# A change to a kernel

A Trainium2 kernel in raw Bass. Each change is traced through the code before it is run; then its result is given, and at the end why.

## The inputs

From the reference program:

~~~python
D_MODEL = 1024
BATCH = 1
SEQ = 512
DEPTH = 1
DEC_BATCH = 8
DEC_SEQ = 4
PAST_LEN = 4096
PAGE_SIZE = 128
HEAD_DIM = 64
Q_BLOCK = 128
NSA_HEADS = 8
NSA_KV_GROUPS = 2
NSA_HPG = NSA_HEADS // NSA_KV_GROUPS
CMP_LEN = 32
CMP_STRIDE = 16
CMP_HIDDEN = 2 * HEAD_DIM
SLC_LEN = 64
SLC_TOPN = 16
SLC_Q_BLOCK = 64
NSA_WIN = 512
FORCE_BONUS = 1.0e4
RWKV_HEADS = 8
RWKV_W = RWKV_HEADS * HEAD_DIM
R_DECAY = 64
R_ICLR = 64
R_GATE = 128
SHIFT_W = 3 * RWKV_W + R_DECAY + R_ICLR + R_GATE
GN_EPS = 64e-5
DIL_CONFIGS = ((128, 1), (512, 4), (2048, 16))
DIL_HPG = 4
DIL_HEADS = DIL_HPG * len(DIL_CONFIGS)
DIL_W = DIL_HEADS * HEAD_DIM
FF_HIDDEN = -(-8 * D_MODEL // (3 * 256)) * 256
NSA_Q = NSA_HEADS * HEAD_DIM
NSA_KV = 2 * NSA_KV_GROUPS * HEAD_DIM
NSA_GATE = 3 * NSA_HEADS
IN_SPLITS = (NSA_Q, NSA_KV, NSA_KV, NSA_KV, NSA_GATE, SHIFT_W, DIL_W, DIL_W, DIL_W, 3 * D_MODEL)
IN_W = sum(IN_SPLITS)
DEEPNORM_ALPHA = (2 * DEPTH) ** 0.25
DEEPNORM_BETA = (8 * DEPTH) ** -0.25
~~~

The reference program's inputs, by name, type and shape:

~~~text
x_prompt: float32 [1, 512, 1024]
x_sample: float32 [8, 4, 1024]
cache_nsa_cmp: float32 [1, 320, 2, 2, 128, 64]
cache_nsa_slc: float32 [1, 320, 2, 2, 128, 64]
cache_nsa_win: float32 [1, 8, 2, 2, 512, 64]
state_rwkv: float32 [1, 8, 8, 64, 64]
state_rwkv_shift: float32 [1, 8, 1, 1792]
cache_dil0: float32 [1, 8, 2, 4, 128, 64]
cache_dil1: float32 [1, 8, 2, 4, 512, 64]
cache_dil2: float32 [1, 8, 2, 4, 2048, 64]
page_table: int32 [8, 32]
c_prompt: float32 [1, 1024]
c_sample: float32 [8, 1024]
w_ada: float32 [1, 1024, 6144]
b_ada: float32 [1, 6144]
w_in: float32 [1, 1024, 8472]
phi_w1: float32 [1, 2, 32, 64, 128]
phi_pe: float32 [1, 2, 32, 64]
phi_w2: float32 [1, 2, 128, 64]
rw_mu: float32 [1, 1792]
rw_w0: float32 [1, 512]
rw_w2: float32 [1, 64, 512]
rw_a0: float32 [1, 512]
rw_a2: float32 [1, 64, 512]
rw_g2: float32 [1, 128, 512]
rw_kk: float32 [1, 512]
rw_ka: float32 [1, 512]
rw_rk: float32 [1, 8, 64]
rw_gn_g: float32 [1, 512]
rw_gn_b: float32 [1, 512]
w_br_a: float32 [1, 512, 1024]
w_br_b: float32 [1, 512, 1024]
w_br_c: float32 [1, 256, 1024]
w_o: float32 [1, 1024, 1024]
ln1_g: float32 [1, 1024]
ln1_b: float32 [1, 1024]
ln2_g: float32 [1, 1024]
ln2_b: float32 [1, 1024]
w_ffn1: float32 [1, 1024, 5632]
w_ffn2: float32 [1, 2816, 1024]
~~~

## The kernel

This version passes the check below. Parts that the changes do not touch are left out, as marked.

~~~python
import math
from contextlib import ExitStack
import numpy as np
import concourse.bass as bass
from concourse import mybir
P = 128
D = 1024
KD = D // P
SEQ = 512
DB, DT = 8, 4
NS = DB * DT
NT = SEQ + NS
HN = NT // 2
HD = 64
# ... lines 15 to 17 left out
GRP = 2
HPG = 4
# ... lines 20 to 24 left out
BIG = 1e30
DIL = ((128, 1), (512, 4), (2048, 16))
NC_P = (SEQ - 32) // 16 + 1
NC_S = (PAST + DT - 32) // 16 + 1
NBLK = PAST // 64 + 1
# ... lines 30 to 37 left out
AX = mybir.AxisListType.X
# ... lines 39 to 64 left out
def slopes(n):
    return [2.0 ** (-8.0 * (i + 1) / n) for i in range(n)]
class Chain:
    def __init__(self, eng, sem):
        self.eng, self.sem, self.n = eng, sem, 0
# ... lines 70 to 73 left out
def sem_maker(nc, ctx, phase):
# ... lines 75 to 78 left out
    def make(name):
        held.append(nc.alloc_semaphore(f"{phase}_{name}"))
# ... lines 81 to 84 left out
    return lambda name, shape, dt=F32: ctx.enter_context(nc.sbuf_tensor(f"{phase}_{name}", shape, dt))
def ps_maker(nc, ctx, phase):
    return lambda name, shape: ctx.enter_context(nc.psum_tensor(f"{phase}_{name}", shape, F32))
def conditioning(nc, a, m):
    with ExitStack() as ctx:
        sem, sb, ps = (f(nc, ctx, "ada") for f in (sem_maker, sb_maker, ps_maker))
# ... lines 91 to 95 left out
        wada = sb("wada", [P, 4, ADA_W])
# ... lines 97 to 185 left out
ADA_W = 2048
# ... lines 187 to 224 left out
    heads = [[next(p), i, p] for i, p in enumerate(programs)]
    while heads:
        first = min(heads, key=lambda x: (x[0], x[1]))
# ... lines 228 to 240 left out
        sem, sb, ps = (f(nc, ctx, "inp") for f in (sem_maker, sb_maker, ps_maker))
        self.nc, self.a, self.m = nc, a, m
        groups = [g for n in self.ORDER for g in GROUPS if TILE0[n] <= g[2] < TILE0[n] + TILES[n]]
        self.tiles = [(c + j * P, t0 + j, min(P, w - j * P)) for c, w, t0 in groups for j in range(-(-w // P))]
# ... lines 245 to 250 left out
        self.wh, self.wl = sb("wh", [P, 2, KD, P], F32R), sb("wl", [P, 2, KD, P], F32R)
# ... lines 252 to 264 left out
        self.ch = sem("ch")
    def at(self, n, k=0.0):
# ... lines 267 to 300 left out
        elif n in self.gates:
# ... lines 302 to 317 left out
        ident, acc, o = self.m["ident"], self.acc, self.o
# ... lines 319 to 418 left out
    for g, (win, _) in enumerate(DIL):
# ... lines 420 to 432 left out
        for g, (win, _) in enumerate(DIL):
# ... lines 434 to 442 left out
    for name, w, heads, rows, cut in (("dil2", 2048, 8, 1, 28), ("dil1", 512, 8, 4, 4), ("win", 512, 4, 4, 4), ("dil0", 128, 8, 16, 1)):
# ... lines 444 to 451 left out
    first, last = 15, len(proj.tiles) - 2
# ... lines 453 to 463 left out
CH = 64
# ... lines 465 to 472 left out
class Mixer:
    def __init__(self, nc, a, m, ctx, proj):
        sem, sb, ps = (f(nc, ctx, "rw") for f in (sem_maker, sb_maker, ps_maker))
# ... lines 476 to 493 left out
        self.S = sb("S", [P, 4, HD])
# ... lines 495 to 502 left out
        self.B, self.C, self.D = ps("B", [P, 2, 512]), ps("C", [P, 2, 512]), ps("D", [P, 512])
        self.uses = 0
        self.pach, self.sach, self.nach = (sem(n) for n in ("pach", "sach", "nach"))
        self.consts, self.sht, self.ch, self.free = (sem(n) for n in ("consts", "sht", "ch", "free"))
        self.pbl, self.mixed, self.squashed, self.lora, self.lorad, self.squares, self.summed, self.rooted = (
            sem(n) for n in ("pbl", "mixed", "squashed", "lora", "lorad", "squares", "summed", "rooted"))
        self.bonused, self.bsum, self.cumd, self.exps, self.final, self.turned, self.tkept = (
            sem(n) for n in ("bonused", "bsum", "cumd", "exps", "final", "turned", "tkept"))
# ... lines 511 to 513 left out
        self.s0, self.x1, self.x1k, self.osp, self.ok, self.u, self.uk, self.sd, self.sk, self.od, self.oadd, self.cch = (
            sem(n) for n in ("s0", "x1", "x1k", "osp", "ok", "u", "uk", "sd", "sk", "od", "oadd", "cch"))
        self.mean, self.cen, self.var, self.std, self.gated, self.normed, self.nch, self.back, self.fin, self.fink = (
            sem(n) for n in ("mean", "cen", "var", "std", "gated", "normed", "nch", "back", "fin", "fink"))
    at = staticmethod(lambda h: (slice((h % 2) * 64, (h % 2) * 64 + 64), h // 2))
# ... lines 519 to 737 left out
        pos, at = self.pos, self.at
        half = (slice(0, CH), slice(CH, P))
# ... lines 740 to 837 left out
        pos, at, C, S = self.pos, self.at, self.C, self.S
# ... lines 839 to 891 left out
        nc, C = self.nc, self.C
# ... lines 893 to 907 left out
    def state_vector(self, dve):
        C, S = self.C, self.S
# ... lines 910 to 992 left out
class SampleRecurrence:
    HR = HD // 2
    HH = HR // 2
    def __init__(self, nc, a, m, ot, sem, sb):
        self.a, self.out, self.ot = a, m["sample_state_out"], ot
        self.S = sb("sS", [P, self.HR, HD])
        self.tmp = sb("stmp", [P, self.HH, HD])[:, :, :]
        self.qs = sb("sq_", [P, DT, 6, HD])
        self.q = [self.qs[:, t] for t in range(DT)]
        self.vs = sb("vs", [P, DT, self.HR])
        self.sa = sb("sa", [P, self.HR])
        self.o = sb("o", [P, DT, self.HR])
        self.loaded, self.ch, self.done, self.back = (sem(s) for s in ("sloaded", "sch", "sdone", "sback"))
    def load(self, sp, part):
        st, HR = self.a["state_rwkv"][0].rearrange("b h i j -> (b h) i j"), self.HR
# ... lines 1008 to 1015 left out
    def vector(self, dve, start, pace):
# ... lines 1017 to 1020 left out
        for t in range(DT):
            r, d, k, kk, b = (self.q[t][:, j, :] for j in range(5))
            for i in range(2):
                at = start + pace * (2 * t + i)
                half = slice(i * self.HH, (i + 1) * self.HH)
# ... lines 1026 to 1060 left out
        sem, sb = (f(nc, ctx, "rws") for f in (sem_maker, sb_maker))
# ... lines 1062 to 1083 left out
class Compression:
    NSEQ = DB + 1
    NR = 6
    def __init__(self, nc, a, m, ctx):
        sem, sb, ps = (f(nc, ctx, "cmp") for f in (sem_maker, sb_maker, ps_maker))
# ... lines 1089 to 1104 left out
        first = sb("R", [P, 4, 2, 1024])
# ... lines 1106 to 1114 left out
        self.pT = ps("pT", [P, 4, 512])
# ... lines 1116 to 1151 left out
    def tensor(self, pe):
        m, pT, pH, pK, hid, w2 = self.m, self.pT, self.pH, self.pK, self.hid, self.w2
# ... lines 1154 to 1232 left out
    def scalar(self, act):
# ... lines 1234 to 1243 left out
        for w in range(len(self.steps)):
# ... lines 1245 to 1254 left out
            nc.scalar.activation(self.hid[:, w % 2, 0:nw], self.pH[:, w % 2, 0:nw], ACT.Gelu_apprx_tanh,
                                 bias=self.hc[:, c // 2:c // 2 + 1]).then_inc(self.act, 1)
    def vector(self, dve):
        m, pt = self.m, self.pt
        ch = Chain(dve, self.ix)
# ... lines 1260 to 1290 left out
                k = dve.tensor_copy(m["kcT"][gp, s, 0:NC_S], x[gp, 0:NC_S])
                if self.joint(i):
                    k = dve.tensor_copy(m["kcT"][gp, DB, 0:NC_P], x[gp, 257:257 + NC_P])
# ... lines 1294 to 1296 left out
                    k = dve.tensor_copy(m["vc"][0:n, s, h, gp], x[0:n, h * HD:(h + 1) * HD])
                if self.joint(i):
                    k = dve.tensor_copy(m["vc"][0:NC_P, DB, 0, gp], x[0:NC_P, 2 * HD:3 * HD])
# ... lines 1300 to 1313 left out
class Dilated:
    NK = 129
    PIECE = 43
    NB = 3
    def __init__(self, nc, a, m, ctx, cmp):
        sem, sb = (f(nc, ctx, "sdi") for f in (sem_maker, sb_maker))
# ... lines 1320 to 1322 left out
        self.qt = sb("qt", [NS, 768])
        self.q = sb("q", [P, 3, HD])
        self.bias = sb("bias", [P, 3, self.NK])
        self.s = sb("s", [P, 3, self.NK])
        self.st = sb("st", [P, 4, 3])
        self.tot = sb("tot", [P, 2])
        self.o = sb("o", [P, 3, 3, HD])
        self.oo = sb("oo", [P, HD])
        self.fl, self.qtr, self.qk, self.qst, self.loaded, self.sx, self.ex, self.ch, self.fin, self.ft, self.used = (
            sem(n) for n in ("fl", "qtr", "qk", "qst", "loaded", "sx", "ex", "ch", "fin", "ft", "used"))
        self.here = [sem(f"kv{i}") for i in range(self.NB)]
        keys = [[(g, 0, p) for p in range(3)] for g in range(3)]
# ... lines 1335 to 1363 left out
    def sync(self, sp):
# ... lines 1365 to 1367 left out
        sp.dma_start(self.bias[:, :, :], a["c_dbias"]).then_inc(self.loaded, 16)
        self.load(sp, 0)
        sp.wait_ge(self.qk, 2)
        sp.dma_start(a["QC"], self.qt[:, :]).then_inc(self.qst, 16)
        sp.wait_ge(self.qst, 16)
        for h in range(4):
            sp.dma_start(self.q[NS * h:NS * (h + 1), :, :],
                         a["QC"].rearrange("q (g h d) -> q g h d", g=3, h=4)[:, :, h, :]).then_inc(self.loaded, 16)
        for i in range(1, len(self.order)):
            if i >= self.NB:
                sp.wait_ge(self.used, i - self.NB + 1)
# ... lines 1379 to 1384 stand in the diff
            sp.dma_start(x["qA"][g * HD:(g + 1) * HD, :, :],
                         a["PT"][t + g * 256:t + (g + 1) * 256, 0:SEQ].rearrange("(n d) t -> d n t", d=HD)).then_inc(m["queries_in"], 16)
        sp.dma_start(x["distc"], a["c_distc"].rearrange("n p k -> p n k")).then_inc(m["keys_in"], 16)
        sp.wait_ge(self.used, last + 1)
        for i, (name, col) in enumerate((("kvs", "slc"), ("kvw", "win"))):
            t = TILE0[name] * P
            sp.dma_start(x["kA"][:, i, :], a["PT"][t:t + P, 0:SEQ]).then_inc(m["keys_in"], 16)
            c = TM_COL[col] + P
            sp.dma_start(x["vA"][:, i, :, :], a["TM"][0:SEQ, c:c + P].rearrange("(k p) c -> p k c", p=P)).then_inc(m["keys_in"], 16)
        sp.wait_ge(self.used, last + 2)
        sp.dma_start(x["dist"], a["c_dist"].rearrange("n p k -> p n k")).then_inc(m["keys_in"], 16)
    def at(self, i, k):
        return 0.5 + 1.8 * i + k
    def tensor(self, pe):
# ... lines 1399 to 1408 left out
        pe.wait_ge(cmp.ok, len(cmp.steps))
        pe.transpose(cmp.pK[0:HD, 0, 0:P], self.oo[:, :], m["ident"][:, :]).then_inc(self.ft, 1)
    def scalar(self, act):
        nc, s, st = self.nc, self.s, self.st
        for g in range(3):
            yield self.at(self.order.index((g, 0, 2)), 1.7)
            act.wait_ge(self.sx, g + 1)
            nc.scalar.activation(s[:, g, :], s[:, g, :], ACT.Exp, bias=st[:, 0, g:g + 1], accum_out=st[:, 1, g:g + 1]).then_inc(self.ex, 1)
        yield self.at(len(self.order), -0.2)
        act.wait_ge(self.sx, 4)
# ... lines 1419 to 1426 stand in the diff
        c = Chain(dve, self.ch)
        yield -2
        dve.wait_ge(self.qtr, 1)
        dve.tensor_scalar(qt[:, 0:512], cmp.pH[0:NS, 1, :], HD ** -0.5, None, ALU.mult).then_inc(self.qk, 1)
        dve.tensor_scalar(qt[:, 512:768], cmp.pK[0:NS, 1, 0:256], HD ** -0.5, None, ALU.mult).then_inc(self.qk, 1)
        n = self.PIECE
        for i, (g, v, p) in enumerate(self.order):
            x = self.kv[:, i % self.NB]
            r = slice(p * n, (p + 1) * n)
# ... lines 1436 to 1439 left out
            if v == 0:
# ... lines 1441 to 1444 left out
                if p == 2:
                    yield self.at(i, 1.6)
                    c(dve.tensor_tensor(s[:, g, :], s[:, g, :], self.bias[:, g, :], ALU.add))
                    dve.tensor_reduce(st[:, 0, g:g + 1], s[:, g, :], AX, ALU.max, negate=True).then_inc(self.sx, 1)
            else:
                dve.wait_ge(self.ex, g + 1)
# ... lines 1451 to 1455 left out
        dve.tensor_reduce(tot[:, 0:1], st[:, 0, :], AX, ALU.min).then_inc(self.sx, 1)
# ... lines 1457 to 1459 left out
        dve.wait_ge(self.ex, 4)
# ... lines 1461 to 1466 left out
        dve.scalar_tensor_tensor(oo[:, :], o[:, 2, 0, :], st[:, 2, 2:3], oo[:, :], ALU.mult, ALU.add).then_inc(self.fin, 1)
# ... lines 1468 to 1471 left out
            dve.tensor_copy(m["ocT"][r, h // 2, SEQ:NT], cmp.pK[0:HD, 0, NS * h:NS * (h + 1)])
# ... lines 1473 to 1552 left out
def merge(nc, a, m):
    BR = (("w_br_a", "oaT", 4), ("w_br_b", "obT", 4), ("w_br_c", "ocT", 2))
    NB = 10
    with ExitStack() as ctx:
        sem, sb, ps = (f(nc, ctx, "mrg") for f in (sem_maker, sb_maker, ps_maker))
        w = sb("w", [P, 3, NB, P])
        wh, wl = sb("wh", [P, 2, NB, P], F32R), sb("wl", [P, 2, NB, P], F32R)
# ... lines 1560 to 1565 left out
        xloaded, xhigh, xlow, whigh, wlow, sig, done, used, ch, out, oused, merged = (
# ... lines 1567 to 1576 left out
        with nc.Block() as block:
# ... lines 1578 to 1610 left out
            def _(act):
                def weights(i):
                    act.wait_ge(loaded[i % 3], arrived(i))
                    if i >= 2:
                        act.wait_ge(done if i < KD + 2 else out, 3 * (i - 1) if i < KD + 2 else i - KD - 1)
                    nc.scalar.activation(wh[:, i % 2, 0:chunks(i)], w[:, i % 3, 0:chunks(i)], ACT.Copy).then_inc(whigh, 1)
# ... lines 1617 to 1662 left out
            def _(dve):
                c = Chain(dve, ch)
                def weights(i):
                    dve.wait_ge(whigh, i + 1)
                    split_low(dve, wl[:, i % 2, 0:chunks(i)], w[:, i % 3, 0:chunks(i)], wh[:, i % 2, 0:chunks(i)]).then_inc(wlow, 1)
# ... lines 1668 to 1706 left out
def feed_forward(nc, a, m):
# ... lines 1708 to 1712 left out
    with ExitStack() as ctx:
        sem, sb, ps = (f(nc, ctx, "ffn") for f in (sem_maker, sb_maker, ps_maker))
        fh, fl = sb("fh", [P, NF, NT], F32R), sb("fl", [P, NF, NT], F32R)
        w, wh, wl = m["fw"], m["fwh"], m["fwl"]
# ... lines 1717 to 1720 left out
        hsplit, whigh, wsplit, done, sd, used, used2, ch = (sem(s) for s in ("hsplit", "whigh", "wsplit", "done", "sd", "used", "used2", "ch"))
# ... lines 1722 to 1736 left out
        with nc.Block() as block:
# ... lines 1738 to 1791 left out
            def _(act):
                def shift(k):
# ... lines 1794 to 1799 left out
                    nc.scalar.activation(tmps[k % 3][:, 0:SEQ], m["xT"][:, k, 0:SEQ], ACT.Identity,
                                         bias=m["modT"][:, 3 * KD + k, 0:1], scale=m["modT"][:, 4 * KD + k, 0:1]).then_inc(shifted, 1)
# ... lines 1802 to 1805 left out
                def weights(i):
                    nk = PIECES[i][3]
                    act.wait_ge(loaded[i % 3], 16 * (i // 3))
                    act.wait_ge(done, i - 2)
                    nc.scalar.activation(wh[:, i % 3, 0:nk], w[:, i % 3, 0:nk], ACT.Copy).then_inc(whigh, 1)
# ... lines 1811 to 1836 left out
            def _(dve):
# ... lines 1838 to 1840 left out
                def scale(k):
# ... lines 1842 to 1862 left out
                def split(i):
                    nk = PIECES[i][3]
                    dve.wait_ge(whigh, i - 2)
                    split_low(dve, wl[:, i % 3, 0:nk], w[:, i % 3, 0:nk], wh[:, i % 3, 0:nk]).then_inc(wsplit, 1)
# ... lines 1867 to 1888 left out
                for j, (t, h) in enumerate(work):
                    if j % 2 == 0:
                        dve.wait_ge(turned, j + 1)
                        dve.tensor_copy(ys[j][0:rows(t), :], banks[0:rows(t), j % 8, :]).then_inc(kept[0], 1)
# ... lines 1893 to 1996 stand in the diff
                            pe.wait_ge(mread, 1)
                        pe.wait_ge(wl[l % 4], 16 * (l // 4 + 1))
                        modulation_step(pe, pM[:, :], m["cT"], wada[:, l % 4, :], l % KD).then_inc(mstep, 1)
                    if i in turn_at:
# ... lines 2001 to 2109 stand in the diff
                        dve.wait_ge(mturned, n + 1)
                        c(modulation_rows(dve, m, pM[:, :], (2 + 2 * n) * KD))
                        if n:
                            c(dve.tensor_scalar(m["modT"][:, 4 * KD:5 * KD, :], m["modT"][:, 4 * KD:5 * KD, :], 1.0, None, ALU.add))
# ... lines 2114 to 2131 stand in the diff
    HALVES = ((0, 33), (33, NBLK))
    with ExitStack() as ctx:
        sem, sb, ps = (f(nc, ctx, "sna") for f in (sem_maker, sb_maker, ps_maker))
        K = sb("K", [P, 6, 2048])
        V = sb("V", [P, 6, 2048])
        KT = sb("KT", [P, 8, 512])
        qd = sb("qd", [P, 2, HPG, NS])
        QD = sb("QD", [P, DB, 32])
        QX = sb("QX", [P, DB, 2, GRP, 32])
# ... lines 2141 to 2152 left out
        score = sb("score", [P, 2, NBLK])
# ... lines 2154 to 2172 left out
        at = NBLK * NBLK + 33 * NBLK
# ... lines 2174 to 2178 left out
        pS = ps("pS", [P, 2, 512])
# ... lines 2180 to 2182 left out
        pO = ps("pO", [P, 512])
        lq_, lc, ln_, lt, lv, zero, built, kt, kk, su, sx, new, nadd = (sem(x) for x in (
# ... lines 2185 to 2188 left out
        mx, ex, tr, tk, pv, od, nt, nk, fin, ft, ch = (sem(x) for x in ("mx", "ex", "tr", "tk", "pv", "od", "nt", "nk", "fin", "ft", "ch"))
# ... lines 2190 to 2202 left out
        with nc.Block() as block:
# ... lines 2204 to 2234 left out
            def _(pool):
# ... lines 2236 to 2242 left out
                def keys(item):
                    if item in (4, 5):
                        pool.wait_ge(kt, 4 * (item - 3))
                    elif item >= 6:
                        pool.wait_ge(kt, last_turn(item - 6))
                    gather(K[:, slot_of(item)], 0, item, kg[slot_of(item)])
                def values(j):
                    dst, done, _ = value_home(j)
                    if j < 4:
                        pool.wait_ge(rk, 2)
                    elif j < 6:
                        pool.wait_ge(wpv, 2)
                    elif j < 8:
                        pool.wait_ge(kt, last_turn(j + 4))
                    elif j < 12:
                        pool.wait_ge(pv, 4)
                    elif j < 14:
                        pool.wait_ge(pv, 8)
                    else:
                        pool.wait_ge(kt, last_turn(j - 2))
                    gather(dst, 2, j, done)
# ... lines 2264 to 2283 left out
            def output(copy, i):
                f, g, n = i // 8, i // 4 % 2, i % 4
                r = slice((n % 2) * HD, (n % 2) * HD + HD)
                src = pK[g * HD:(g + 1) * HD, f, 0:P].rearrange("p (b g q n) -> p g n b q", b=4, g=2, q=DT)[:, g, n]
                copy(m["oaT"][r, 2 * g + n // 2, SEQ + 16 * f:SEQ + 16 * f + 16].rearrange("p (b q) -> p b q", q=DT), src)
            @block.tensor
            def _(pe):
                ident = m["ident"]
                def turn(k):
# ... lines 2293 to 2296 left out
                    else:
                        item = (k - 8) // 16 * 4 + b
# ... lines 2299 to 2315 left out
                def units():
# ... lines 2317 to 2392 left out
                def selected():
# ... lines 2394 to 2404 left out
                    def values(f, t):
                        n = 8 * f + t
                        pe.wait_ge(tk, n + 1)
                        if t == 0:
                            pe.wait_ge(wod if f == 0 else od, 2 if f == 0 else 1)
                        h, lq = t // 4, t % 4
                        homes = [value_home(8 * f + 4 * h + b) for b in range(4)]
                        for _, done, count in homes:
                            pe.wait_ge(done, count)
                        for j in range(4):
                            l = 4 * lq + 2 * (j % 2) + j // 2
                            for b in range(4):
                                v = homes[b][0].rearrange("p (g x) -> p g x", g=GRP)[:, :, l * HD:(l + 1) * HD]
                                i = pe.matmul(pO[32 * b:32 * b + 32, 256 + f * P:256 + (f + 1) * P], pp[:, n % 2, j * P + 32 * b:j * P + 32 * b + 32], v,
                                              start=(t == 0 and j == 0), stop=False)
                        i.then_inc(pv, 1)
# ... lines 2421 to 2444 left out
            def _(act):
                def units():
# ... lines 2447 to 2498 left out
            def _(dve):
                c = Chain(dve, ch)
                def first():
# ... lines 2502 to 2591 left out
                def selected():
                    late = []
                    for j in range(16):
# ... lines 2595 to 2601 left out
                        dve.sem_inc(sx, 1)
                def masked():
                    for f in range(2):
                        for w in range(8):
# ... lines 2606 to 2609 left out
                            dve.wait_ge(sx, 3 + 8 * f + w)
# ... lines 2611 to 2617 left out
                        dve.tensor_reduce(sst[:, f, 0:1], smax[:, f, :], AX, ALU.max, negate=True).then_inc(mx, 1)
                def last():
                    for f in range(2):
                        yield 72.5 if f == 0 else 96
                        dve.wait_ge(ex, 4 * f + 4)
# ... lines 2623 to 2628 left out
                weave(first(), window(), selected(), masked(), last())
                dve.wait_ge(ft, 1)
                for i in range(8):
                    output(dve.tensor_copy, i)
def build(nc, a):
    with ExitStack() as ctx:
        def sb(name, shape, dt=F32):
            return ctx.enter_context(nc.sbuf_tensor(name, shape, dt))
        m = {
            "ident": sb("ident", [P, P]), "headones": sb("headones", [P, P]),
# ... lines 2639 to 2644 stand in the diff
            m[name] = ctx.enter_context(nc.semaphore(name))
        with ExitStack() as mixer:
            m["obT"] = mixer.enter_context(nc.sbuf_tensor("obT", [P, 4, NT], F32))
            with ExitStack() as first:
                for name in ("hh", "hl"):
                    m[name] = first.enter_context(nc.sbuf_tensor(name, [P, KD, NT], F32R))
                for phase in FIRST:
                    phase(nc, a, m)
            for name, chunks in (("oaT", 4), ("ocT", 2)):
# ... lines 2654 to 2665 left out
            m["fw"] = mixer.enter_context(nc.sbuf_tensor("fw", [P, 3, KD, P], F32))
# ... lines 2667 to 2678 left out
def constants():
    c = {}
    c["ident"] = np.eye(P, dtype=np.float32)
    c["headones"] = np.kron(np.eye(2), np.ones((HD, HD))).astype(np.float32)
    c["reset"] = np.tile((np.arange(SEQ) % CH != 0).astype(np.float32), (P, 1))
    s, t = np.arange(P)[:, None] % CH, np.arange(CH)[None, :]
    mk = [((s // (2 * n) == t // (2 * n)) & (s // n % 2 == 0) & (t // n % 2 == 1)) for n in (1, 2, 4, 8, 16, 32)]
    mk += [s < t, s <= t, (s // 2 == t // 2) & (s % 2 == 1) & (t % 2 == 0), s == t]
    c["masks"] = np.stack(mk).astype(np.float32)
# ... lines 2688 to 2696 stand in the diff
    c["same"] = (r[:, None] // 4 == r[None, :] // 4).astype(np.float32)
    w, j = np.arange(2 * P)[:, None] * 16, np.arange(NBLK)[None, :] * 64
    c["ovl"] = ((w < j + 64) & (w + 31 >= j)).astype(np.float32)
    c["forced"] = np.tile(1e4 * np.isin(np.arange(NBLK), (0, NBLK - 2, NBLK - 1)), (P, 1)).astype(np.float32)
    c["tri"] = np.tril(np.ones((NBLK, NBLK)), -1).astype(np.float32)
    l = np.array([2 * lp + par for par in range(2) for lp in range(2)])
    x = np.concatenate([(4 * np.arange(P)[None, :] + l[:, None]).ravel(), 512 + np.arange(DT)])
    rel = 512 + q[:, None] - x[None, :]
    c["wbias"] = np.where((rel >= 0) & (rel <= 512), -slope[:, None] * rel, -BIG).astype(np.float32)
# ... lines 2706 to 2743 left out
    for i, (shape, name) in enumerate(_OUTS):
        args["o_" + name] = nc.dram_tensor(f"out_{i}_dram", shape, F32, kind="ExternalOutput").ap()
    for name, shape in _SCRATCH:
# ... lines 2747 to 2750 left out
~~~

## The check

Each version is built for the chip and then run in the instruction-level simulator with its race detector on. The run must end, and the outputs must be finite and agree with the reference within bounds. A version can fail by a data race, a semaphore race, a deadlock, NaN or inf, wrong values, a read of memory that it has not written, or a refusal by the build. The simulator fills memory that was never written with NaN and refuses most reads of bytes that still belong to an earlier tile. The race detector takes semaphore waits and drains, with what follows from them, as order. Queue order serves between TensorE's matmuls and transposes, except in the row-tile case below; on another engine it does not order a compute instruction's write after an earlier compute instruction's read, whatever the distance. It also counts as data races, when nothing orders them, two engines on one PSUM bank and 32-partition quadrant, reads included; two matmuls from different row tiles of one tiling mode into one bank and quadrant; and two Pool instructions in which different Q7 cores both read or both write the same 16 partitions, the cores being counted from each operand's start partition. A wait on an engine's compute instruction covers its earlier compute instructions. Most reads of SBUF or PSUM bytes last written under another tensor's name are refused, padding included.

## Change 1, to the kernel above

~~~diff
--- before.py
+++ after.py
@@ -1379,6 +1379,7 @@
             self.load(sp, i)
         last = len(self.order) - self.NB + 1
         x = prompt_tiles(m)
+        sp.dma_start(m["qscale"][:, :], a["c_qscale"]).then_inc(m["queries_in"], 16)
         sp.wait_ge(self.used, last)
         t = TILE0["qa"] * P
         for g in range(GRP):
@@ -1419,8 +1420,9 @@
         nc.scalar.activation(st[:, 3, :], st[:, 0, :], ACT.Exp, scale=-1.0, bias=self.tot[:, 0:1]).then_inc(self.ex, 1)
         yield 50
         qA = prompt_tiles(self.m)["qA"]
-        act.wait_ge(self.m["queries_in"], 32)
-        nc.scalar.activation(qA, qA, ACT.Copy, scale=HD ** -0.5).then_inc(self.m["queries_scaled"], 1)
+        act.wait_ge(self.m["queries_in"], 48)
+        for n in range(HPG):
+            nc.scalar.activation(qA[:, n, :], qA[:, n, :], ACT.Identity, scale=self.m["qscale"][:, n:n + 1]).then_inc(self.m["queries_scaled"], 1)
     def vector(self, dve):
         cmp, m = self.cmp, self.m
         q, qt, s, st, tot, o, oo = self.q, self.qt, self.s, self.st, self.tot, self.o, self.oo
@@ -1893,104 +1895,129 @@
 def prompt_attention(nc, a, m):
     SA = slopes(GRP * HPG)
     SC = slopes(12)
-    units = [(qt, "A", h) for qt in range(4) for h in range(8)] + [(qt, "C", h) for qt in range(4) for h in range(4)]
+    units = [(qt, "A", n) for qt in range(4) for n in range(HPG)] + [(qt, "C", n) for qt in range(4) for n in range(2)]
     NU = len(units)
-    mod_at = [4 + l for l in range(KD)] + [17 + l for l in range(KD)]
-    turn_at = [mod_at[KD - 1] + 3, mod_at[2 * KD - 1] + 3]
-    outs = [(31, 0, 4), (33, 4, 4), (35, 8, 4), (38, 12, 4), (46, 16, 4), (53, 20, 4)]
+    NA = 4 * HPG
+    mod_at = [2 + l for l in range(KD)] + [13 + l for l in range(KD)]
+    turn_at = [mod_at[KD - 1] + 2, mod_at[2 * KD - 1] + 2]
+    scale_at = 9
     with ExitStack() as ctx:
         sem, sb, ps = (f(nc, ctx, "pat") for f in (sem_maker, sb_maker, ps_maker))
         qC = sb("qC", [P, 6, SEQ])
         kC = sb("kC", [P, 6, SEQ])
         vC = sb("vC", [P, 4, 768])
         qA, kA, vA, dist, distc = (prompt_tiles(m)[n] for n in ("qA", "kA", "vA", "dist", "distc"))
-        s = sb("s", [P, 3, 3, SEQ])
-        pT = sb("pT", [P, 2, 3, SEQ])
-        st = sb("st", [P, 6, 4, 4])
-        tot = sb("tot", [P, 6, 2])
-        oc = sb("oc", [P, NU // 2, P])
+        s = sb("s", [P, 3, 3, 2, SEQ])
+        pT = sb("pT", [P, 3, 2, SEQ])
+        dg = sb("dg", [P, 2, 6, P])
+        st = sb("st", [P, 4, 4, 6])
+        tot = sb("tot", [P, 4, 2, 2])
         pS = ps("pS", [P, 3, 512])
         pX = ps("pX", [P, 2, 512])
         pO = ps("pO", [P, 2, 512])
         pM = ps("pM", [P, 512])
         wada = sb("wada", [P, 4, ADA_W])
         mm = sb("mm", [P, 2, 512])
-        qs, sc, sr, sx, sxt, ex, ee, tr, tk, pv, oe, ch = (
-            sem(n) for n in ("qs", "sc", "sr", "sx", "sxt", "ex", "ee", "tr", "tk", "pv", "oe", "ch"))
+        qs, sc, sr, sxt, ex, ee, diag, tr, tk, pv, oe, ch = (
+            sem(n) for n in ("qs", "sc", "sr", "sxt", "ex", "ee", "diag", "tr", "tk", "pv", "oe", "ch"))
         wl = [sem(f"wl{i}") for i in range(4)]
         mstep, mevac, mturned, mread = (sem(n) for n in ("mstep", "mevac", "mturned", "mread"))
-        loadedC, oturned, okept = sem("loadedC"), sem("oturned"), sem("okept")
+        loadedC = sem("loadedC")
         NLOADC = 16 * 3
-        def branch(u, b):
-            qt, kind, h = units[u]
+        def keys(u, b):
+            qt, kind, _ = units[u]
+            if kind == "A":
+                return (0, NC_P) if b == 0 else (0, (qt + 1) * P)
+            k0 = max(0, qt - 1) if b == 0 else 0
+            return k0, (qt + 1 - k0) * P
+        def head(u, j):
+            qt, kind, n = units[u]
+            return HPG * j + n if kind == "A" else 2 * n + j
+        def operands(u, b, j):
+            qt, kind, n = units[u]
             qc = slice(qt * P, (qt + 1) * P)
+            r = slice(j * HD, (j + 1) * HD)
+            k0, w = keys(u, b)
             if kind == "A":
-                g, n = h // HPG, h % HPG
-                r = slice(g * HD, (g + 1) * HD)
-                if b == 0:
-                    return qA[r, n, qc], m["kcT"][r, DB, 0:NC_P], 0, NC_P, [m["vc"][0:NC_P, DB, 0, r]], SA[h], distc[:, qt, 0:NC_P]
-                return (qA[r, n, qc], kA[r, b - 1, 0:(qt + 1) * P], 0, (qt + 1) * P,
-                        [vA[:, b - 1, k, r] for k in range(qt + 1)], SA[h], dist[:, 0, (3 - qt) * P:SEQ])
-            r = slice((h % 2) * HD, (h % 2) * HD + HD)
-            t = 2 * b + h // 2
-            k0 = max(0, qt - 1) if b == 0 else 0
-            c0 = (4 * b + h) * HD
-            return (qC[r, t, qc], kC[r, t, k0 * P:(qt + 1) * P], k0 * P, (qt + 1 - k0) * P,
-                    [vC[:, k, c0:c0 + HD] for k in range(k0, qt + 1)], SC[4 * b + h],
-                    dist[:, 1 + b, (3 - qt + k0) * P:SEQ])
-        others = lambda u: len([x for x in range(u) if units[x][1] == "C"])
+                return qA[r, n, qc], m["kcT"][r, DB, 0:NC_P] if b == 0 else kA[r, b - 1, 0:w]
+            return qC[r, 2 * b + n, qc], kC[r, 2 * b + n, k0 * P:k0 * P + w]
+        def bias(u, b, j):
+            qt, kind, n = units[u]
+            k0, w = keys(u, b)
+            if kind == "A":
+                return (distc[:, qt, 0:w] if b == 0 else dist[:, 0, (3 - qt) * P:SEQ]), SA[head(u, j)]
+            return dist[:, 1 + b, (3 - qt + k0) * P:SEQ], SC[4 * b + head(u, j)]
+        def value_tiles(u, b, j):
+            qt, kind, n = units[u]
+            k0, w = keys(u, b)
+            if kind == "A":
+                r = slice(j * HD, (j + 1) * HD)
+                return [m["vc"][0:NC_P, DB, 0, r]] if b == 0 else [vA[:, b - 1, k, r] for k in range(qt + 1)]
+            c = (4 * b + head(u, j)) * HD
+            return [vC[:, k, c:c + HD] for k in range(k0, qt + 1)]
+        def tiles(u, b):
+            return -(-keys(u, b)[1] // P)
+        def items(u, b):
+            return [(0, 1)] if tiles(u, b) <= 2 else [(0,), (1,)]
+        first = [0]
+        for w in range(3 * NU):
+            first.append(first[-1] + len(items(w // 3, w % 3)))
+        others = lambda u: max(0, u - NA)
         with nc.Block() as block:
             @block.sync
             def _(sp):
+                def weights(l):
+                    t = (2 + 2 * (l // KD)) * KD * P
+                    sp.dma_start(wada[:, l % 4, :], a["w_ada"][0, l % KD * P:(l % KD + 1) * P, t:t + ADA_W]).then_inc(wl[l % 4], 16)
+                for l in range(4):
+                    weights(l)
                 for buf, name in ((qC, "qc"), (kC, "kc")):
                     t = TILE0[name] * P
                     sp.dma_start(buf[:, :, :], a["PT"][t:t + 768, 0:SEQ].rearrange("(n p) t -> p n t", p=P)).then_inc(loadedC, 16)
                 c = TM_COL["vc"]
                 sp.dma_start(vC[:, :, :], a["TM"][0:SEQ, c:c + 768].rearrange("(k p) c -> p k c", p=P)).then_inc(loadedC, 16)
-                for l in range(2 * KD):
-                    if l >= 4:
-                        sp.wait_ge(mstep, l - 3)
-                    t = (2 + 2 * (l // KD)) * KD * P
-                    sp.dma_start(wada[:, l % 4, :], a["w_ada"][0, l % KD * P:(l % KD + 1) * P, t:t + ADA_W]).then_inc(wl[l % 4], 16)
+                for l in range(4, 2 * KD):
+                    sp.wait_ge(mstep, l - 3)
+                    weights(l)
                 new_cache_rows(sp, a, m["token_rows_out"])
             @block.tensor
             def _(pe):
                 def score(u, b):
-                    if u:
-                        pe.wait_ge(sr, 3 * (u - 1) + b + 1)
-                    q, k, _, n, _, _, _ = branch(u, b)
-                    pe.matmul(pS[:, b, 0:n], q, k, start=True, stop=True).then_inc(sc, 1)
+                    w = 3 * u + b
+                    if w:
+                        pe.wait_ge(sr, 2 * w - 1)
+                    for j in range(2):
+                        q, k = operands(u, b, j)
+                        pe.matmul(pS[:, (2 * w + j) % 3, 0:keys(u, b)[1]], q, k, start=True, stop=True).then_inc(sc, 1)
                 def turn(u, b):
                     w = 3 * u + b
-                    pe.wait_ge(ex, 3 * u + b + 1)
-                    if w >= 2:
-                        pe.wait_ge(tk, w - 1)
-                    n = branch(u, b)[3]
-                    for k in range(-(-n // P)):
-                        c = min(P, n - k * P)
-                        i = pe.transpose(pX[0:c, w % 2, k * P:(k + 1) * P], s[:, u % 3, b, k * P:k * P + c], m["ident"][:, :])
-                    i.then_inc(tr, 1)
-                def values(u):
-                    if u >= 2:
+                    pe.wait_ge(diag, u + 1)
+                    n, at = keys(u, b)[1], tiles(u, b) * P
+                    for x, heads in enumerate(items(u, b)):
+                        item = first[w] + x
+                        if item >= 2:
+                            pe.wait_ge(tk, item - 1)
+                        for y, j in enumerate(heads):
+                            for k in range(tiles(u, b)):
+                                c = min(P, n - k * P)
+                                i = pe.matmul(pX[0:c, item % 2, y * at + k * P:y * at + (k + 1) * P], s[:, u % 3, b, j, k * P:k * P + c],
+                                              dg[:, u % 2, 3 * j + b, :], start=True, stop=True)
+                        i.then_inc(tr, 1)
+                def values(u, b):
+                    w = 3 * u + b
+                    if b == 0 and u >= 2:
                         pe.wait_ge(oe, u - 1)
-                    for b in range(3):
-                        pe.wait_ge(tk, 3 * u + b + 1)
-                        vs = branch(u, b)[4]
-                        for k, v in enumerate(vs):
-                            i = pe.matmul(pO[:, u % 2, b * HD:(b + 1) * HD], pT[0:v.shape[0], u % 2, b, k * P:(k + 1) * P], v,
-                                          start=(k == 0), stop=(k == len(vs) - 1))
+                    pe.wait_ge(tk, first[w + 1])
+                    vs = [value_tiles(u, b, j) for j in range(2)]
+                    for k in range(len(vs[0])):
+                        for j in range(2):
+                            v = vs[j][k]
+                            i = pe.matmul(pO[j * HD:(j + 1) * HD, u % 2, 0:P], v, pT[0:v.shape[0], w % 3, j, k * P:(k + 1) * P],
+                                          start=(b == 0 and k == 0), stop=(b == 2 and k == len(vs[0]) - 1))
                     i.then_inc(pv, 1)
-                def out(n):
-                    _, first, count = outs[n]
-                    pe.wait_ge(oe, 2 * (first + count))
-                    if n:
-                        pe.wait_ge(okept, n)
-                    else:
-                        pe.wait_ge(mread, 2)
-                    for j in range(count):
-                        i = pe.transpose(pM[:, j * P:(j + 1) * P], oc[:, first + j, :], m["ident"][:, :])
-                    i.then_inc(oturned, 1)
-                for i in range(NU + 6):
+                pe.wait_ge(m["queries_scaled"], HPG)
+                pe.wait_ge(m["keys_in"], 16 * 6)
+                for i in range(NU + 3):
                     if i in mod_at:
                         l = mod_at.index(i)
                         if l == KD:
@@ -2001,109 +2028,114 @@
                         n = turn_at.index(i)
                         pe.wait_ge(mevac, n + 1)
                         modulation_turn(pe, pM[:, :], mm[:, n], m["ident"]).then_inc(mturned, 1)
+                    if i == NA:
+                        pe.wait_ge(qs, 6)
+                    if i < NU:
+                        score(i, 0)
+                    if 3 <= i:
+                        values(i - 3, 2)
                     if 2 <= i < NU + 2:
                         turn(i - 2, 0)
+                    if i < NU:
+                        score(i, 1)
+                    if 2 <= i < NU + 2:
                         turn(i - 2, 1)
+                        values(i - 2, 0)
                     if i < NU:
-                        if i == 0:
-                            pe.wait_ge(m["queries_scaled"], 1)
-                            pe.wait_ge(m["keys_in"], 16 * 6)
-                        elif i == 32:
-                            pe.wait_ge(qs, 1)
-                        for b in range(3):
-                            score(i, b)
+                        score(i, 2)
                     if 2 <= i < NU + 2:
                         turn(i - 2, 2)
-                    if 3 <= i < NU + 3:
-                        values(i - 3)
-                    for n in range(len(outs)):
-                        if outs[n][0] == i:
-                            out(n)
+                        values(i - 2, 1)
             @block.scalar
             def _(act):
-                for i in range(NU + 6):
-                    if i == 8:
-                        act.wait_ge(loadedC, NLOADC)
-                        nc.scalar.activation(qC[:, :, :], qC[:, :, :], ACT.Copy, scale=HD ** -0.5).then_inc(qs, 1)
+                def exps(u, b):
+                    w = 3 * u + b
+                    for j in range(2):
+                        x = s[:, u % 3, b, j, 0:keys(u, b)[1]]
+                        act.wait_ge(sr, 2 * w + j + 1)
+                        nc.scalar.activation(x, x, ACT.Exp, scale=-1.0, bias=st[:, u % 4, 0, 3 * j + b:3 * j + b + 1],
+                                             accum_out=st[:, u % 4, 1, 3 * j + b:3 * j + b + 1]).then_inc(ex, 1)
+                def keep(u, b):
+                    w = 3 * u + b
+                    n = tiles(u, b) * P
+                    r = min(keys(u, b)[1], P)
+                    if w >= 3:
+                        act.wait_ge(pv, w - 2)
+                    for x, heads in enumerate(items(u, b)):
+                        item = first[w] + x
+                        act.wait_ge(tr, item + 1)
+                        nc.scalar.activation(pT[0:r, w % 3, heads[0]:heads[-1] + 1, 0:n],
+                                             pX[0:r, item % 2, 0:len(heads) * n].rearrange("p (j q) -> p j q", q=n), ACT.Copy).then_inc(tk, 1)
+                for i in range(NU + 2):
+                    if scale_at <= i < scale_at + 6:
+                        if i == scale_at:
+                            act.wait_ge(loadedC, NLOADC)
+                        t = i - scale_at
+                        nc.scalar.activation(qC[:, t, :], qC[:, t, :], ACT.Identity, scale=m["qscale"][:, HPG + t:HPG + t + 1]).then_inc(qs, 1)
                     if i + 1 in turn_at:
                         n = turn_at.index(i + 1)
                         act.wait_ge(mstep, KD * (n + 1))
                         nc.scalar.activation(mm[:, n, :], pM[:, :], ACT.Copy).then_inc(mevac, 1)
-                    if 2 <= i < NU + 2:
-                        u = i - 2
-                        if u >= 2:
-                            act.wait_ge(pv, u - 1)
-                        for b in range(3):
-                            n = branch(u, b)[3]
-                            r = min(n, P)
-                            c = -(-n // P) * P
-                            w = 3 * u + b
-                            act.wait_ge(tr, w + 1)
-                            nc.scalar.activation(pT[0:r, u % 2, b, 0:c], pX[0:r, w % 2, 0:c], ACT.Copy).then_inc(tk, 1)
-                    for n, (at, first, count) in enumerate(outs):
-                        if at + 1 == i or (i == NU + 5 and at == i):
-                            act.wait_ge(oturned, n + 1)
-                            x = pM[:, :].rearrange("p (c q) -> p c q", c=4)
-                            if n < 4:
-                                nc.scalar.activation(m["oaT"][:, :, n * P:(n + 1) * P], x, ACT.Copy).then_inc(okept, 1)
-                            else:
-                                for j in range(2):
-                                    qt = 2 * (n - 4) + j
-                                    k = nc.scalar.activation(m["ocT"][:, :, qt * P:(qt + 1) * P], x[:, 2 * j:2 * j + 2], ACT.Copy)
-                                k.then_inc(okept, 1)
-                    if i < NU:
-                        for b in range(3):
-                            n = branch(i, b)[3]
-                            act.wait_ge(sx, 3 * i + b + 1)
-                            nc.scalar.activation(s[:, i % 3, b, 0:n], s[:, i % 3, b, 0:n], ACT.Exp, bias=st[:, i % 6, 0, b:b + 1],
-                                                 accum_out=st[:, i % 6, 1, b:b + 1]).then_inc(ex, 1)
-                        if units[i][1] == "C":
-                            act.wait_ge(sxt, others(i) + 1)
-                            nc.scalar.activation(st[:, i % 6, 3, 0:3], st[:, i % 6, 0, 0:3], ACT.Exp, scale=-1.0,
-                                                 bias=tot[:, i % 6, 0:1]).then_inc(ee, 1)
+                    for b in range(3):
+                        if i >= 2:
+                            keep(i - 2, b)
+                        if i < NU:
+                            exps(i, b)
+                    if i < NU and units[i][1] == "C":
+                        act.wait_ge(sxt, others(i) + 1)
+                        e = st[:, i % 4, 3, :]
+                        nc.scalar.activation(e, e, ACT.Exp).then_inc(ee, 1)
             @block.vector
             def _(dve):
                 c = Chain(dve, ch)
-                dve.wait_ge(m["keys_in"], 16 * 6)
                 def biased(u, b):
-                    _, _, _, n, _, slope, dm = branch(u, b)
-                    dve.wait_ge(sc, 3 * u + b + 1)
-                    if u >= 3:
-                        dve.wait_ge(tr, 3 * (u - 3) + b + 1)
-                    dve.scalar_tensor_tensor(s[:, u % 3, b, 0:n], dm, -slope, pS[:, b, 0:n], ALU.mult, ALU.add).then_inc(sr, 1)
-                def top(u, b):
-                    n = branch(u, b)[3]
-                    dve.wait_ge(sr, 3 * u + b + 1)
-                    x = st[:, u % 6, 0, b:b + 1]
-                    if units[u][1] == "A" and b == 0:
-                        c(dve.tensor_reduce(x, s[:, u % 3, b, 0:n], AX, ALU.max, negate=True))
-                        dve.tensor_scalar(x, x, 1e20, None, ALU.min).then_inc(sx, 1)
-                    else:
-                        dve.tensor_reduce(x, s[:, u % 3, b, 0:n], AX, ALU.max, negate=True).then_inc(sx, 1)
+                    w = 3 * u + b
+                    for j in range(2):
+                        x, slope = bias(u, b, j)
+                        n = keys(u, b)[1]
+                        dve.wait_ge(sc, 2 * w + j + 1)
+                        if u >= 3:
+                            dve.wait_ge(tr, first[w - 9 + 1])
+                        dve.tensor_tensor_reduce(s[:, u % 3, b, j, 0:n], pS[:, (2 * w + j) % 3, 0:n], x, -slope, 1e20, ALU.add, ALU.min,
+                                                 st[:, u % 4, 0, 3 * j + b:3 * j + b + 1]).then_inc(sr, 1)
+                pair = lambda x: x.rearrange("p (j b) -> p j b", j=2)
+                def shares(u):
+                    top, e, t = pair(st[:, u % 4, 0, :]), pair(st[:, u % 4, 3, :]), tot[:, u % 4, 0, :]
+                    dve.wait_ge(sr, 6 * u + 6)
+                    c(dve.tensor_reduce(t, top, AX, ALU.min))
+                    dve.tensor_tensor(e, t.unsqueeze(2).to_broadcast([P, 2, 3]), top, ALU.subtract).then_inc(sxt, 1)
                 def weights(u):
-                    qt, kind, h = units[u]
-                    dve.wait_ge(ex, 3 * u + 3)
-                    den, w, e = (st[:, u % 6, j, 0:3] for j in (1, 2, 3))
+                    qt, kind, n = units[u]
+                    dve.wait_ge(ex, 6 * u + 6)
+                    den, w, e = (st[:, u % 4, x, :] for x in (1, 2, 3))
                     if kind == "A":
-                        g = m["gateP"][:, qt, 3 * h:3 * h + 3]
+                        g = m["gateP"][:, qt, :].rearrange("p (j n b) -> p j n b", j=GRP, n=HPG)[:, :, n, :]
                         c(dve.tensor_scalar(den, den, 1e-30, None, ALU.max))
                         c(dve.reciprocal(den, den))
-                        c(dve.tensor_tensor(w, den, g, ALU.mult))
+                        c(dve.tensor_tensor(pair(w), pair(den), g, ALU.mult))
                     else:
+                        t = tot[:, u % 4, 1, :]
                         dve.wait_ge(ee, others(u) + 1)
                         c(dve.tensor_tensor(den, den, e, ALU.mult))
-                        c(dve.tensor_reduce(tot[:, u % 6, 1:2], den, AX, ALU.add))
-                        c(dve.reciprocal(tot[:, u % 6, 1:2], tot[:, u % 6, 1:2]))
-                        c(dve.tensor_scalar(w, e, tot[:, u % 6, 1:2], None, ALU.mult))
-                def combine(u):
-                    h = units[u][2]
-                    dve.wait_ge(pv, u + 1)
-                    o = oc[:, u // 2, (h % 2) * HD:(h % 2) * HD + HD]
-                    x = lambda b: pO[:, u % 2, b * HD:(b + 1) * HD]
-                    w = lambda b: st[:, u % 6, 2, b:b + 1]
-                    c(dve.tensor_scalar(o, x(0), w(0), None, ALU.mult))
-                    c(dve.scalar_tensor_tensor(o, x(1), w(1), o, ALU.mult, ALU.add))
-                    dve.scalar_tensor_tensor(o, x(2), w(2), o, ALU.mult, ALU.add).then_inc(oe, 1)
+                        c(dve.tensor_reduce(t, pair(den), AX, ALU.add))
+                        c(dve.reciprocal(t, t))
+                        c(dve.tensor_tensor(pair(w), pair(e), t.unsqueeze(2).to_broadcast([P, 2, 3]), ALU.mult))
+                    if u >= 2:
+                        dve.wait_ge(tr, first[3 * (u - 1)])
+                    dve.tensor_tensor(dg[:, u % 2, :, :], m["ident"][:, :].unsqueeze(1).to_broadcast([P, 6, P]),
+                                      w.unsqueeze(2).to_broadcast([P, 6, P]), ALU.mult).then_inc(diag, 1)
+                def output(u):
+                    qt, kind, n = units[u]
+                    qc = slice(qt * P, (qt + 1) * P)
+                    dve.wait_ge(pv, 3 * u + 3)
+                    if kind == "A":
+                        r = slice((n % 2) * HD, (n % 2) * HD + HD)
+                        for j in range(2):
+                            i = dve.tensor_copy(m["oaT"][r, 2 * j + n // 2, qc], pO[j * HD:(j + 1) * HD, u % 2, 0:P])
+                    else:
+                        i = dve.tensor_copy(m["ocT"][:, n, qc], pO[:, u % 2, 0:P])
+                    i.then_inc(oe, 1)
+                dve.wait_ge(m["keys_in"], 16 * 6)
                 for i in range(NU + 4):
                     if i - 1 in turn_at:
                         n = turn_at.index(i - 1)
@@ -2114,18 +2146,16 @@
                         dve.sem_inc(mread, 1)
                     if i < NU:
                         biased(i, 0)
+                    if i >= 4:
+                        output(i - 4)
+                    if i < NU:
                         biased(i, 1)
-                        top(i, 0)
-                        biased(i, 2)
-                        top(i, 1)
-                        top(i, 2)
-                        if units[i][1] == "C":
-                            dve.wait_ge(sx, 3 * i + 3)
-                            dve.tensor_reduce(tot[:, i % 6, 0:1], st[:, i % 6, 0, 0:3], AX, ALU.min).then_inc(sxt, 1)
                     if 1 <= i <= NU:
                         weights(i - 1)
-                    if i >= 4:
-                        combine(i - 4)
+                    if i < NU:
+                        biased(i, 2)
+                        if units[i][1] == "C":
+                            shares(i)
 def sample_nsa(nc, a, m):
     W = 512
     NU = 8 + 64
@@ -2639,6 +2669,7 @@
             "prm": sb("prm", [P, NPROW]), "gateP": sb("gateP", [P, 4, 24]),
             "cT": sb("cT", [P, KD, 32]),
             "modT": sb("modT", [P, MODT, 1 + DB]),
+            "qscale": sb("qscale", [P, HPG + 6]),
         }
         for name in ("copied", "shift_rows_out", "token_rows_out", "sample_state_out", "prompt_state_out", "y_out0", "y_out1",
                      "queries_in", "queries_scaled", "keys_in"):
@@ -2688,9 +2719,12 @@
     c["lane"] = (np.arange(P, dtype=np.int32) % 8).reshape(P, 1)
     rel = np.arange(P)[:, None] - np.arange(SEQ)[None, :] + SEQ - P
     ok = [rel >= 0] + [(rel >= 0) & (rel <= w) & (rel % d == 0) for w, d in DIL]
-    c["dist"] = np.stack([np.where(o, rel, BIG) for o in ok]).astype(np.float32)
+    c["dist"] = np.stack([np.where(o, -rel, -BIG) for o in ok]).astype(np.float32)
     rel = np.arange(SEQ).reshape(4, P, 1) - (16 * np.arange(32) + 31)
-    c["distc"] = np.where(rel >= 0, rel, BIG).astype(np.float32)
+    c["distc"] = np.where(rel >= 0, -rel, -BIG).astype(np.float32)
+    half = np.arange(P) // HD
+    slope = [np.array(slopes(GRP * HPG))[HPG * half + n] for n in range(HPG)] + [np.array(slopes(12))[2 * t + half] for t in range(6)]
+    c["qscale"] = (HD ** -0.5 / np.stack(slope, 1)).astype(np.float32)
     r = np.arange(P)
     q, slope = r // 4 % 4, np.array(slopes(8))[r // 16 % 2 * 4 + r % 4]
     c["cbias"] = (-slope[:, None] * (PAST + q[:, None] - 16 * np.arange(NC_S) - 31)).astype(np.float32)
~~~

### Trace

1. Hunks in order.
 - Dilated.sync: new DMA into `m["qscale"]`, `queries_in` +16.
 - Dilated.scalar: wait 48, four Identity activations on `qA[:, n, :]`, each incrementing `queries_scaled`.
 - `prompt_attention` setup: 24 units of two heads; `s` [P,3,3,2,512], `pT` [P,3,2,512], `dg` added, `oc` removed, `st`/`tot` reshaped; new semaphore `diag`; `sx`, `oturned`, `okept` gone.
 - sync: four `wada` loads move first.
 - tensor: `pS` by (2w+j)%3, `pX` by item%2, `pO` by u%2 and partition half j; matmul by `dg` replaces the transpose.
 - scalar: `exps`, `keep`, six `qC` scalings, `qs` to 6.
 - vector: `tensor_tensor_reduce`, `shares`, `weights`, `output`.
 - build: `qscale` [P,10]. Constants: `dist`, `distc` negated, `qscale` added.

2. `queries_in`: the two `qA` DMAs plus `qscale` give 48, all that is visible, and ACT waits `48`. Partial completions cannot meet a full-total wait. `qscale` is written whole before ACT reads columns 0..3. Four increments meet `pe.wait_ge(m["queries_scaled"], HPG)`. The later read of columns 4..9 is in the same ACT queue, after that wait.

3. Arithmetic. `qA` row half g, index n is head 4g+n; its scale is 1/(8·slope[4g+n]). The DVE op gives (qk/slope - rel)·(-slope) = -(qk - slope·rel), with a running min from 1e20, if the operands are scale, start value, ops, accumulator; the values chosen fit that order only. `Exp` with scale -1 and bias min gives exp(score - max). Masked: at least 1e30·2^-8 = 3.9e27, so a row with no key has min 1e20, exp gives 0. Its `den` is raised to 1e-30 and its weight is about 1e30·gate. Could 1e30 in `dg` give inf? The exp row is 0, off-diagonal entries are 0·1e30 = 0; products are finite zeros. For C, t=2b+n with half j is slope 2t+j = 4b+2n+j, the index in `SC[4 * b + head(u, j)]`.

4. `pS`. Score w writes indices 2w and 2w+1, replacing 2w-3 and 2w-2. The wait `sr >= 2w-1` covers index 2w-2. For w=1: banks 2 and 0, wait 1, index 0 read. For w=71: indices 142, 143, wait 141. The heads sit in different row tiles (partitions 0 and 64) but in different banks, and reuse of a bank always passes `sr`. No bank has two row tiles unordered.

5. `pX`. Two tiles or fewer: both heads in one item, at most 2·256 = 512 columns. Three or four tiles: one head per item. The compressed branch has 31 keys: c=31, `keep` copies 31 rows, `values` reads `0:v.shape[0]` = 31. Item k waits `tk >= k-1`, so item k-2 is evacuated. `tr` and `tk` rise in the same item order on both engines. All columns read were written: n is tiles·128 and each matmul writes 128 columns. `start=True` clears bits and not data, and nothing in `pX` accumulates.

6. `pO`. For u, j=0 writes partitions 0..63 and j=1 writes 64..127 of bank u%2, start only at b=0, k=0. Does one head's start erase the other? By the Trainium skill's page "PSUM — Partial Sum Buffer", the clear reaches the written 32-partition quadrants of the bank; the halves are quadrants 0-1 and 2-3. Units u and u+1 use different banks. K=31 and K=128 matmuls both start at row 0 and differ in tiling mode, so they are not two row tiles of one mode. Reuse waits `oe >= u-1`, which is `output(u-2)`.

7. `pT` slot w%3: `pv >= w-2` is values w-3. Issue order of values in trip i: 3(i-3)+2, 3(i-2), 3(i-2)+1, rising. Trip 26 issues values(23,2), so `pv` ends at 72, as `output(23)` needs.

8. `s` slot u%3: `tr >= first[w-8]` covers turn w-9. PE reads after `diag`, which follows `ex >= 6u+6`. `dg` slot: `tr >= first[3(u-1)]` covers all turns of u-2. `w` is read by the unchained `dg` op; is its rewrite four units later ordered on DVE? The rewrite waits `ex` of unit u+4, and ACT reached that only after a later DVE `sr`, which covers the earlier read. `top` read by `shares` is covered by `sxt`, then `ee`, waited in `weights`. `den` is last touched by chained DVE operations before the `sr` that ACT waits for.

9. Deadlock, middle trip i=10. PE: score(10,0) needs biased(9,2); turn(8,0) needs `diag` 9, from weights(8) in DVE trip 9; score(10,1) needs biased(10,0); values(8,0) needs keep(8,0), behind exps(9,2); turn(8,2) may need keep(8,1), behind exps(10,0), whose scores were issued first. DVE weights(9) needs `ex` 60, from ACT trip 9, whose last keep needs turn(7,2) in PE trip 9. No edge points forward. Trips 0 and 1 have no turns; the tail runs ACT to 25, PE to 26, DVE to 27, and output(23) falls in trip 27.

10. Modulation. Steps at 2..9 and 13..20, turns at 11 and 22. ACT evacuates at 10 (`mstep` 8) and 21 (`mstep` 16). DVE reads `pM` at 12 and 23. PE at 13 has the wait `mread` 1, met at DVE trip 12, which needs only PE trip 11. The removed `out` was the only waiter on `mread` 2, and nothing writes `pM` afterwards. `wada` slot l waits `mstep` l-3, the step that read l-4.

11. `qC`: loaded by 48, scaled in ACT trips 9..14 into six `qs`; PE waits `qs >= 6` at i=16, the first C unit. ACT's own trip 14 is reached without C scores. `sxt` and `ee` count u-16+1, C units only.

12. Weights and outputs. `den` index 3j+b matches `dg` index 3j+b. Gate index 3(4j+n)+b matches the split `(j n b)`. C weight is e/sum(e·den), e = exp(max_b - max). Output A: head 4j+n has rows (n%2)·64, chunk 2j+n//2; the 64-row shift stays on quadrant starts. Output C: rows j·64, chunk n, head 2n+j. Each DVE op has at most one PSUM input. Banks: 3+2+2+1 = 8.

13. Space: `s` +18432, `dg` +6144, `oc` -12288, others small, so about +12 KiB per partition. The phase's own tiles are 129472 bytes and the prompt tiles about 25088. Whether `xT` and `fw` live then is in lines left out, so the total cannot be formed. This stays the main open risk, with the argument order of `tensor_tensor_reduce`.

14. Weighing: no race, lost increment or cyclic wait appears. The riskiest new access is the three-branch accumulation in one `pO` bank by both heads, closed by `start=(b == 0 and k == 0)` on separate quadrants and `pe.wait_ge(oe, u - 1)`. The forecast is a pass, with space as the residual doubt.

Verdict before the run: it passes the check (chance of passing: 77 in 100).

### Result

The version passed the check. It also gave the right result on a Trainium2 chip.

## Why change 1 passed

A near version failed with a data race:

~~~text
PsumBankConflict: PSUM bank conflict (core 0): DVE READ(pat_pO) and the earlier PE WRITE(pat_pO) both use PSUM bank 6, partitions 0-31, and nothing orders them: the earlier instruction is PE instruction #7559 and engine DVE is only synchronized with PE instructions through #7556.
Prior Instruction I-13014 :  PE Matmult wait:S[pat_tk]>=8 out=[dt.float32@pat_pO_set+256:[[512, 64], [1, 128]]] in=[dt.float32@pat_pT_set+1024:[[3072, 128], [1, 128]], dt.float32@shared_set+3776:[[8256, 128], [1, 64]]] start_tensor_calc=False stop_tensor_calc=False tile_size=(128, 64) tile_position=(0, 0) 
[cut]
~~~

From that version to this one (the hunks that bear on the fault; 2 others are left out):

~~~diff
--- before.py
+++ after.py
@@ -1913,7 +1913,7 @@
         st = sb("st", [P, 4, 4, 6])
         tot = sb("tot", [P, 4, 2, 2])
-        pS = ps("pS", [P, 2, 2, 512])
+        pS = ps("pS", [P, 3, 512])
         pX = ps("pX", [P, 2, 512])
-        pO = ps("pO", [P, 4, P])
+        pO = ps("pO", [P, 2, 512])
         pM = ps("pM", [P, 512])
         wada = sb("wada", [P, 4, ADA_W])
@@ -2006,6 +2006,6 @@
                 def values(u, b):
                     w = 3 * u + b
-                    if b == 0 and u >= 4:
-                        pe.wait_ge(oe, u - 3)
+                    if b == 0 and u >= 2:
+                        pe.wait_ge(oe, u - 1)
                     pe.wait_ge(tk, first[w + 1])
                     vs = [value_tiles(u, b, j) for j in range(2)]
@@ -2013,5 +2013,5 @@
                         for j in range(2):
                             v = vs[j][k]
-                            i = pe.matmul(pO[j * HD:(j + 1) * HD, u % 4, :], v, pT[0:v.shape[0], w % 3, j, k * P:(k + 1) * P],
+                            i = pe.matmul(pO[j * HD:(j + 1) * HD, u % 2, 0:P], v, pT[0:v.shape[0], w % 3, j, k * P:(k + 1) * P],
                                           start=(b == 0 and k == 0), stop=(b == 2 and k == len(vs[0]) - 1))
                     i.then_inc(pv, 1)
@@ -2132,7 +2132,7 @@
                         r = slice((n % 2) * HD, (n % 2) * HD + HD)
                         for j in range(2):
-                            i = dve.tensor_copy(m["oaT"][r, 2 * j + n // 2, qc], pO[j * HD:(j + 1) * HD, u % 4, :])
+                            i = dve.tensor_copy(m["oaT"][r, 2 * j + n // 2, qc], pO[j * HD:(j + 1) * HD, u % 2, 0:P])
                     else:
-                        i = dve.tensor_copy(m["ocT"][:, n, qc], pO[:, u % 4, :])
+                        i = dve.tensor_copy(m["ocT"][:, n, qc], pO[:, u % 2, 0:P])
                     i.then_inc(oe, 1)
                 dve.wait_ge(m["keys_in"], 16 * 6)
@@ -2147,4 +2147,7 @@
                     if i < NU:
                         biased(i, 0)
+                    if i >= 4:
+                        output(i - 4)
+                    if i < NU:
                         biased(i, 1)
                     if 1 <= i <= NU:
@@ -2154,6 +2157,4 @@
                         if units[i][1] == "C":
                             shares(i)
-                    if i >= 4:
-                        output(i - 4)
 def sample_nsa(nc, a, m):
     W = 512
~~~

The tightest place is `pO`. While DVE runs `output(u)`, PE may already be writing unit u+1. Here `pO = ps("pO", [P, 2, 512])` puts neighbouring units in different banks. Unit u+2 returns to the bank only after `pe.wait_ge(oe, u - 1)`, and DVE reads only after `pv` reaches 3u+3.

The near version had `pO = ps("pO", [P, 4, P])`: four units in one 2 KiB bank, with `oe` waited only four units back. The write in the message, at `+256` with `S[pat_tk]>=8`, is `values(2, 1)`, head 0. The message does not name the unit being read; it is likely `output(0)`. That read came after `biased(4, 2)`, so DVE was ordered through score(4,2), #7556. Two matmuls of `turn(2, 2)` follow, then #7559. The columns were disjoint, but the message's rule is bank and 32-partition quadrant, and the PSUM skill page says the same collision is a real hardware error.

The tighter wait also required moving `output(i - 4)` ahead of `biased(i, 2)`; this version puts it ahead of `biased(i, 1)` as well. Left at the trip's end, it would stand behind `biased(i, 2)`, which needs score(i,2), issued after `values(i - 2, 0)`, which waits for that output: a cycle (not run).

The trace in hindsight. The forecast was right. Step 6 decided it: "Units u and u+1 use different banks", with reuse behind `oe >= u-1`. Step 9's account is incomplete: it gives `values(8,0)` only `keep(8,0)` and omits `oe >= 7`, met by `output(6)` in DVE trip 10 after `biased(10, 0)`; its conclusion still holds. Step 3 inferred the argument order of `tensor_tensor_reduce`, and step 13 left space open because the live tiles were in left-out lines. The pass settles that the build fits, and the correct values support the inferred order. The byte sums 129472, 25088 and net 12288 recount correctly. The chip run also gave the right result.

To carry over. When accumulators of successive units share PSUM, check that a drain on another engine and the next unit's matmuls never meet in one bank and quadrant, disjoint columns included. When the reuse wait is tightened, check also that the drain is not queued behind work PE issues after that wait.
